# A change to a kernel

A Trainium2 kernel in Tile for eight cores. Each change is traced through the code before it is run; then its result is given, and at the end why.

## The inputs

From the reference program:

~~~python
D_MODEL = 1024
BATCH = 1
SEQ = 1024
DEPTH = 1
SSD_HEADS = 16
SSD_HEAD_DIM = 64
SSD_WIDTH = SSD_HEADS * SSD_HEAD_DIM
SSD_GROUPS = 2
SSD_STATE = 128
CONV_WIDTH = 4
CHUNK = 128
CONV_CH = SSD_WIDTH + 2 * SSD_GROUPS * SSD_STATE
ATT_HEADS = 16
ATT_HEAD_DIM = 64
ATT_WIDTH = ATT_HEADS * ATT_HEAD_DIM
Q_BLOCK = 128
MIX_WIDTH = SSD_WIDTH + ATT_WIDTH
IN_SIZES = (SSD_WIDTH, CONV_CH, SSD_HEADS, ATT_WIDTH, ATT_WIDTH, ATT_WIDTH, ATT_HEADS)
IN_WIDTH = sum(IN_SIZES)
D_FF = 4 * D_MODEL
EPS = 1e-5
kernel_name = "hymba_ssd_fox_sqrelu_block"
_first_inputs = setup_float32
_narrow_inputs = setup_float32
~~~

## The kernel

This version passes the check below.

~~~python
import concourse.bass as bass
import concourse.tile as tile
from concourse import mybir
from concourse.kernels.custom_comms.operand import DstId, remote_transfer
from concourse.libnrt import PhysicalAddress, get_dma_mask_from_physical, logical_to_physical_core_id
from concourse.masks import make_identity
F32 = mybir.dt.float32
BF = mybir.dt.bfloat16
AF = mybir.ActivationFunctionType
OP = mybir.AluOpType
GROUPS = [list(range(8))]
EPS = 1e-5
NEG = -1.0e30
NEARLY = 2
def input_shard_spec():
    eight = ("core_a", "core_b", "hbm")
    return {
        "dt_bias": (None, eight),
        "a_log": (None, eight),
        "d_skip": (None, eight),
        "f_bias": (None, eight),
    }
def arms(tc):
    for arm in tc.SwitchCoreId([mybir.EngineType.Pool], n=128):
        me = arm.logical % 8
        base = arm.logical - me
        ps = logical_to_physical_core_id(arm.logical)
        pas, masks = [], []
        for r in range(8):
            pd = logical_to_physical_core_id(base + r)
            pas.append(PhysicalAddress.from_phys(pd))
            masks.append(get_dma_mask_from_physical(ps, pd))
        yield me, pas, masks
def spread(masks, ranks, per):
    taken, got = 0, {}
    for r in sorted(ranks, key=lambda r: bin(masks[r]).count("1")):
        free = [e for e in range(16) if masks[r] >> e & 1 and not taken >> e & 1][:per]
        assert len(free) == per
        got[r] = sum(1 << e for e in free)
        taken |= got[r]
    return got
def all_to_all(cc, sends):
    for me, pas, masks in arms(cc.tc):
        got = spread(masks, range(8), 2)
        for d, f, sem in sends:
            cc.remote_dma_fused(
                [
                    remote_transfer(
                        dst_ids=[DstId(rid=pas[r].rid, pnc=pas[r].pnc)],
                        dma_engine_mask=got[r], remote_sem=sem.sem, src=f(r), dst=d(me),
                    )
                    for r in range(8)
                ]
            )
def to_die(cc, sends):
    for me, pas, masks in arms(cc.tc):
        peers = range(me - me % 4, me - me % 4 + 4)
        got = spread(masks, peers, 4)
        for d, s, sem in sends:
            cc.remote_dma_fused(
                [
                    remote_transfer(
                        dst_ids=[DstId(rid=pas[r].rid, pnc=pas[r].pnc)],
                        dma_engine_mask=got[r], remote_sem=sem.sem, src=s, dst=d(me % 4),
                    )
                    for r in peers
                ]
            )
def exchange(tc, dst, f, expected_ns):
    with tc.collective(replica_groups=GROUPS, shared_outs=[dst], sems=1) as cc:
        all_to_all(cc, [(lambda me: dst[:, me], f, cc.sems[0])])
        cc.wait_inc(cc.sems[0], 16, acquire=[dst], expected_ns=expected_ns)
def gather_to_zero(tc, dsts, srcs):
    n = len(dsts)
    with tc.collective(replica_groups=GROUPS, shared_outs=dsts, sems=n) as cc:
        for me, pas, masks in arms(tc):
            for i in range(n):
                cc.remote_dma_fused(
                    [
                        remote_transfer(
                            dst_ids=[DstId(rid=pas[0].rid, pnc=pas[0].pnc)],
                            dma_engine_mask=masks[0], remote_sem=cc.sems[i].sem, src=srcs[i], dst=dsts[i][:, me],
                        )
                    ]
                )
            if me == 0:
                total = sum(bin(get_dma_mask_from_physical(pas[r].phys, pas[0].phys)).count("1") for r in range(8))
                for i in range(n):
                    cc.wait_inc(cc.sems[i], total, acquire=[dsts[i]])
SYNC = mybir.DependencyInfo(mybir.DependencyClass.Sync, mybir.DependencyReason.DATA)
ORDER = mybir.DependencyInfo(mybir.DependencyClass.NoSync, mybir.DependencyReason.DATA)
def kernel(tc, ins, outs):
    nc = tc.nc
    out = outs[0]
    pid = nc.sync.partition_id()
    low = nc.sync.snap(pid % 4)
    before_low = nc.sync.snap((low + 7) % 8)
    grp = nc.sync.snap(pid // 4)
    ds = bass.ds
    from contextlib import ExitStack
    def after(inst, *others):
        for o in others:
            tc.add_manual_dep(inst.ins, o.ins.name, SYNC, reason="after")
        return inst
    chain = []
    def load(out, in_, *others, depth=2):
        inst = nc.sync.dma_start(out=out, in_=in_)
        if chain:
            tc.add_manual_dep(inst.ins, chain[-1].ins.name, ORDER, reason="order")
        if len(chain) >= depth:
            after(inst, chain[-depth])
        after(inst, *others)
        chain.append(inst)
        return inst
    es = ExitStack()
    const = es.enter_context(tc.sbuf_pool(name="const", bufs=1))
    wpool = es.enter_context(tc.sbuf_pool(name="wbig", bufs=1))
    psum = es.enter_context(tc.psum_pool(name="psum", bufs=1))
    nbufs = {"a": 2, "b": 2, "c": 2, "s": 2}
    def bank(tag="a"):
        return psum.tile([128, 512], F32, tag=tag, name="bk", bufs=nbufs[tag])
    def bankh(tag="a"):
        return psum.tile([128, 1024], BF, tag=tag, name="bkh", bufs=nbufs[tag])
    es3 = ExitStack()
    p3 = es3.enter_context(tc.sbuf_pool(name="p3", bufs=1))
    es1 = ExitStack()
    p1 = es1.enter_context(tc.sbuf_pool(name="p1", bufs=1, side="right"))
    early = [wpool.tile([128, 4096], BF, name=f"early{i}", tag=f"w_up{i + 4}") for i in range(2)]
    def part(i, o, shape):
        n = 1
        for s in shape:
            n *= s
        ap = early[i][:, o : o + n]
        names = "abc"[: len(shape)]
        return ap.rearrange(f"p ({' '.join(names)}) -> p {' '.join(names)}", **dict(zip(names, shape)))
    xb = p1.tile([128, 2, 1024], BF, name="xb", tag="xb")
    xh = p1.tile([6, 1024], BF, name="xh")
    nc.sync.dma_start(out=xb[:, 0, :], in_=ins["x"][0][ds(low * 128, 128), :])
    nc.sync.dma_start(out=xb[:, 1, :], in_=ins["x"][0][ds(low * 128 + 512, 128), :])
    nc.sync.dma_start(out=xh[0:3, :], in_=ins["x"][0][ds(before_low * 128 + 125, 3), :])
    nc.sync.dma_start(out=xh[3:6, :], in_=ins["x"][0][ds(low * 128 + 509, 3), :])
    rows = const.tile([24, 128], BF, name="rows")
    warm = const.tile([128, 1], F32, name="warm")
    nc.vector.memset(warm[:], 0.0)
    nc.scalar.activation(out=warm[:], in_=warm[:], func=AF.Square)
    for i, n in enumerate(["norm_mix_w", "norm_mlp_w", "ssd_norm_w"]):
        nc.scalar.dma_start(out=rows[8 * i : 8 * i + 8, :], in_=ins[n][0].rearrange("(k p) -> k p", p=128))
    cw = ins["conv_w"][0]
    cb_ = ins["conv_b"]
    taps = const.tile([5, 384], BF, name="taps")
    w_in = ins["w_in"][0].rearrange("(k p) n -> p k n", p=128)
    w_bc = p1.tile([128, 8, 2, 128], BF, name="w_bc")
    for i in range(2):
        nc.sync.dma_start(out=w_bc[:, :, i, :], in_=w_in[:, :, ds(grp * 128 + (2048 + 256 * i), 128)])
    for i, src in enumerate([cw, cb_]):
        nc.sync.dma_start(
            out=taps[4 * i : 5 if i else 4, 0:256].rearrange("t (b p) -> t b p", p=128),
            in_=src[:, 1024:1536].rearrange("t (b g p) -> t b g p", b=2, g=2)[:, :, ds(grp, 1), :].rearrange("t b g p -> t b (g p)"),
        )
    nc.sync.dma_start(out=taps[0:4, 256:384], in_=cw[:, ds(pid * 128, 128)])
    nc.sync.dma_start(out=taps[4:5, 256:384], in_=cb_[:, ds(pid * 128, 128)])
    w_v = part(1, 2112, [8, 132])
    nc.sync.dma_start(out=w_v[:, :, 0:128], in_=w_in[:, :, ds(pid * 128 + 4624, 128)])
    nc.sync.dma_start(out=w_v[:, :, 128:130], in_=w_in[:, :, ds(pid * 2 + 2560, 2)])
    nc.sync.dma_start(out=w_v[:, :, 130:132], in_=w_in[:, :, ds(pid * 2 + 5648, 2)])
    hv = const.tile([128, 3, 2], BF, name="hv")
    dcol = const.tile([128, 1], BF, name="dcol")
    for i, n in enumerate(["dt_bias", "f_bias", "a_log"]):
        nc.sync.dma_start(out=hv[:, i, :], in_=ins[n][0:1, :].to_broadcast([128, 2]))
    for h in range(2):
        nc.sync.dma_start(
            out=dcol[64 * h : 64 * h + 64, :], in_=ins["d_skip"][0:1, h : h + 1].to_broadcast([64, 1])
        )
    offs = {"k": 3600, "q": 2576, "x": 1024, "z": 0}
    w = {n: part(0, 2048 + 1024 * i, [8, 128]) for i, n in enumerate(["k", "q"])}
    for n in ["k", "q"]:
        nc.sync.dma_start(out=w[n][:], in_=w_in[:, :, ds(pid * 128 + offs[n], 128)])
    ident = const.tile([128, 128], BF, name="ident")
    identf = const.tile([128, 128], F32, name="identf")
    make_identity(nc, ident[:])
    make_identity(nc, identf[:])
    maskT = const.tile([128, 128], BF, name="maskT")
    maskN = const.tile([128, 128], BF, name="maskN")
    tri = const.tile([128, 128], F32, name="tri")
    onesf = const.tile([128, 128], F32, name="onesf")
    ones1 = const.tile([128, 1], BF, name="ones1")
    nhalf = const.tile([128, 8], F32, name="nhalf")
    nc.vector.memset(onesf[:], 1.0)
    nc.vector.memset(ones1[:], 1.0)
    nc.vector.memset(nhalf[:], -0.5)
    nc.gpsimd.memset(maskT[:], 0.0)
    nc.gpsimd.memset(maskN[:], 0.0)
    nc.gpsimd.affine_select(out=maskT[:], in_=maskT[:], compare_op=OP.is_ge, fill=NEG, base=0, pattern=[[1, 128]], channel_multiplier=-1)
    nc.gpsimd.affine_select(out=maskN[:], in_=maskN[:], compare_op=OP.is_ge, fill=NEG, base=0, pattern=[[-1, 128]], channel_multiplier=1)
    nc.gpsimd.affine_select(out=tri[:], in_=onesf[:], compare_op=OP.is_ge, fill=0.0, base=0, pattern=[[1, 128]], channel_multiplier=-1)
    steps = const.tile([6, 8], F32, name="steps")
    nc.vector.memset(steps[:], 1.0)
    nc.vector.memset(steps[0:3, 0:1], 0.0)
    nc.vector.memset(steps[0:3, 4:5], 0.0)
    inner = const.tile([6, 1], F32, name="inner")
    pid_v = nc.vector.partition_id()
    nc.vector.tensor_copy(out=inner[:], in_=steps[:, ds(pid_v, 1)])
    ssq = const.tile([128, 4], F32, name="ssq")
    rst = const.tile([128, 4], F32, name="rst")
    xn = p1.tile([128, 2, 1024], BF, name="xn", tag="xn")
    jh = p1.tile([128, 1027], BF, name="jh", tag="ux")
    nc.vector.memset(ssq[:], 1.0)
    nc.vector.tensor_tensor_reduce(
        out=xn[:, 0, :], in0=xb[:, 0, :], in1=xb[:, 0, :], scale=1.0, scalar=0.0, op0=OP.mult, op1=OP.add,
        accum_out=ssq[:, 0:1],
    )
    nc.scalar.activation(out=xn[:, 1, :], in_=xb[:, 1, :], func=AF.Square, accum_out=ssq[:, 1:2])
    def scale(i):
        np_ = 6 if i == 2 else 128
        c = slice(i, i + 1)
        ms = nc.vector.tensor_scalar(
            out=ssq[0:np_, c], in0=ssq[0:np_, c], scalar1=1.0 / 1024, scalar2=EPS, op0=OP.mult, op1=OP.add
        )
        if i == 2:
            tc.add_manual_dep(ms.ins, scaled.ins.name, ORDER, reason="order")
        nc.gpsimd.tensor_tensor(out=rst[0:np_, c], in0=ssq[0:np_, c], in1=nhalf[0:np_, 0:1], op=OP.pow)
        if i < 2:
            return nc.vector.tensor_scalar(
                out=xn[:, i, :], in0=xb[:, i, :], scalar1=rst[:, c], scalar2=None, op0=OP.mult
            )
        return nc.vector.tensor_scalar(
            out=xh[:], in0=xh[:], scalar1=rst[0:6, c], scalar2=inner[:], op0=OP.mult, op1=OP.mult
        )
    scale(0)
    scaled = scale(1)
    cols = const.tile([128, 48], F32, name="cols")
    cps0 = bankh()
    nc.tensor.transpose(cps0[:, 0:24], rows[:], ident[0:24, 0:24])
    nc.vector.tensor_copy(out=cols[:, 0:24], in_=cps0[:, 0:24])
    def tap(b, j):
        return cols[:, 24 + 8 * b + j : 25 + 8 * b + j]
    xTo = part(0, 0, [2, 8, 128])
    xTh = part(1, 0, [8, 2, 132])
    for b in range(2):
        for half in range(2):
            tp = bankh("b")
            for k in range(4):
                kk = half * 4 + k
                nc.tensor.transpose(tp[:, k * 128 : k * 128 + 128], xn[:, b, kk * 128 : kk * 128 + 128], ident[:])
            last_xTo = nc.vector.tensor_tensor(
                out=xTo[:, b, half * 4 : half * 4 + 4, :],
                in0=tp[:, 0:512].rearrange("p (k t) -> p k t", k=4),
                in1=cols[:, half * 4 : half * 4 + 4].unsqueeze(2).to_broadcast([128, 4, 128]),
                op=OP.mult,
            )
        (nc.vector.tensor_copy if b else nc.scalar.copy)(out=xTh[:, :, b, 3:131], in_=xTo[:, b])
    cps1 = bankh()
    for b in range(3):
        nc.tensor.transpose(cps1[:, 8 * b : 8 * b + 5], taps[:, 128 * b : 128 * b + 128], ident[0:5, 0:5])
    nc.vector.tensor_scalar(
        out=cols[:, 24:48].rearrange("p (b j) -> p b j", j=8)[:, :, 0:5],
        in0=cps1[:, 0:24].rearrange("p (b j) -> p b j", j=8)[:, :, 0:5], scalar1=0.5, scalar2=None, op0=OP.mult,
    )
    nc.scalar.activation(out=jh[0:6, 0:1024], in_=xh[:], func=AF.Square, accum_out=ssq[0:6, 2:3])
    scale(2)
    tph = bankh("b")
    for k in range(8):
        nc.tensor.transpose(tph[:, k * 8 : k * 8 + 6], xh[:, k * 128 : k * 128 + 128], ident[0:6, 0:6])
    for b in range(2):
        nc.vector.tensor_tensor(
            out=xTh[:, :, b, 0:3], in0=tph[:, 0:64].rearrange("p (k t) -> p k t", t=8)[:, :, 3 * b : 3 * b + 3],
            in1=cols[:, 0:8].unsqueeze(2).to_broadcast([128, 8, 3]), op=OP.mult,
        )
    BCo = part(1, 3168, [2, 2, 128])
    for i in range(2):
        ps = bank("b")
        for k in range(8):
            nc.tensor.matmul(
                ps[:, 0:264].rearrange("p (b t) -> p b t", t=132)[:, :, 0:131], lhsT=w_bc[:, k, i, :],
                rhs=xTh[:, k, :, 0:131], start=(k == 0), stop=(k == 7),
            )
        pv_ = ps[:, 0:264].rearrange("p (b t) -> p b t", t=132)
        accb = p1.tile([128, 2, 128], F32, name="accb", bufs=2)
        nc.vector.tensor_scalar(
            out=accb[:], in0=pv_[:, :, 0:128], scalar1=tap(i, 0), scalar2=tap(i, 4), op0=OP.mult, op1=OP.add
        )
        for t in range(1, 4):
            nc.vector.scalar_tensor_tensor(
                out=accb[:], in0=pv_[:, :, t : t + 128], scalar=tap(i, t), in1=accb[:], op0=OP.mult, op1=OP.add
            )
        thb = p1.tile([128, 2, 128], F32, name="thb", bufs=1)
        nc.scalar.activation(out=thb[:], in_=accb[:], func=AF.Tanh)
        nc.vector.scalar_tensor_tensor(
            out=BCo[:, :, i, :], in0=thb[:], scalar=1.0, in1=accb[:], op0=OP.add, op1=OP.mult
        )
    def later(inst):
        return after(inst, last_xTo)
    xTg = p1.tile([128, 8, 8, 128], BF, name="xTg")
    BCg = p3.tile([128, 4, 2, 2, 128], BF, name="BCg")
    with tc.collective(replica_groups=GROUPS, shared_outs=[xTg[:], BCg[:]], sems=3, alternate_barrier_sems=True) as cc:
        to_die(
            cc,
            [
                (lambda m: xTg[:, m], xTo[:, 0], cc.sems[0]),
                (lambda m: xTg[:, m + 4], xTo[:, 1], cc.sems[1]),
            ],
        )
        cc.wait_inc(cc.sems[0], 16, acquire=[xTg[:, 0:4]], expected_ns=3100)
        cc.wait_inc(cc.sems[1], 16, acquire=[xTg[:, 4:8]], expected_ns=5600)
        to_die(cc, [(lambda m: BCg[:, m], BCo[:], cc.sems[2])])
        cc.wait_inc(cc.sems[2], 16, acquire=[BCg[:]], expected_ns=3000)
    def proj(n, half, tag):
        ps = bank(tag)
        for k in range(8):
            nc.tensor.matmul(
                ps[:].rearrange("p (s t) -> p s t", t=128), lhsT=w[n][:, k, :], rhs=xTg[:, 4 * half : 4 * half + 4, k, :],
                start=(k == 0), stop=(k == 7),
            )
        return ps
    Va = p3.tile([128, 8, 2, 128], BF, name="Va")
    later(nc.gpsimd.memset(Va[:], 1.0))
    raw = p3.tile([128, 8, 4], F32, name="raw")
    for t0 in (0, 3, 6):
        nt = min(3, 8 - t0)
        vps = bank()
        for t in range(t0, t0 + nt):
            o = (t - t0) * 132
            for k in range(8):
                last_v = nc.tensor.matmul(
                    vps[:, o : o + 132], lhsT=xTg[:, t, k, :], rhs=w_v[:, k, :], start=(k == 0), stop=(k == 7)
                )
                if t == 0 and k == 0:
                    first_v = last_v
        vv = vps[:, 0 : nt * 132].rearrange("p (t c) -> p t c", c=132)
        for h in range(2):
            nc.scalar.copy(out=Va[:, t0 : t0 + nt, h, 64 * h : 64 * h + 64], in_=vv[:, :, 64 * h : 64 * h + 64])
        nc.vector.tensor_copy(out=raw[:, t0 : t0 + nt, :], in_=vv[:, :, 128:132])
    w_xz = p1.tile([128, 2, 8, 128], BF, name="w_xz", tag="w_bc")
    w["x"], w["z"] = w_xz[:, 0], w_xz[:, 1]
    for n in ["x", "z"]:
        load(w[n][:], w_in[:, :, ds(pid * 128 + offs[n], 128)], first_v, depth=4)
    w_ot = [wpool.tile([128, 4, 1024], BF, name=f"w_o{k}") for k in range(4)]
    w_upk = [wpool.tile([128, 4096], BF, name=f"w_up{k}") for k in range(4)]
    wu = ins["w_up"][0].rearrange("(k p) n -> p k n", p=128)
    wo = ins["w_out"][0].rearrange("(k p) n -> p k n", p=128)
    for k in range(4):
        load(w_ot[k][:], wo[:, 4 * k : 4 * k + 4, :], last_v)
    for k in range(4):
        load(w_upk[k][:], wu[:, k, :])
    x_own = const.tile([128, 1024], BF, name="x_own")
    load(x_own[:], ins["x"][0][ds(pid * 128, 128), :])
    wf = const.tile([128, 1024], BF, name="wf")
    load(wf[:], ins["norm_final_w"][:].unsqueeze(0).to_broadcast([128, 1024]))
    diagD = const.tile([128, 128], BF, name="diagD")
    dcolf = const.tile([128, 1], F32, name="dcolf")
    tc.add_manual_dep(nc.vector.tensor_copy(out=dcolf[:], in_=dcol[:]).ins, last_xTo.ins.name, ORDER, reason="order")
    nc.vector.tensor_scalar(out=diagD[:], in0=ident[:], scalar1=dcolf[:], scalar2=None, op0=OP.mult)
    GB = p3.tile([128, 8, 128], BF, name="GB")
    GA = p3.tile([128, 8, 128], BF, name="GA")
    later(nc.gpsimd.memset(GB[:], 0.0))
    later(nc.gpsimd.memset(GA[:], 0.0))
    for h in range(2):
        later(nc.gpsimd.memset(GB[:, :, 32 * h + 3 : 32 * h + 6], 1.0))
        later(nc.gpsimd.memset(GA[:, :, 32 * h : 32 * h + 3], 1.0))
    bias4 = const.tile([128, 4], F32, name="bias4")
    sgn4 = const.tile([128, 4], F32, name="sgn4")
    coef4 = const.tile([128, 4], F32, name="coef4")
    nc.vector.memset(sgn4[:, 0:2], 1.0)
    nc.vector.memset(sgn4[:, 2:4], -1.0)
    b_ = nc.vector.tensor_copy(out=bias4[:, 0:2], in_=hv[:, 0, :])
    tc.add_manual_dep(b_.ins, last_xTo.ins.name, ORDER, reason="order")
    b_ = nc.vector.tensor_scalar(out=bias4[:, 2:4], in0=hv[:, 1, :], scalar1=-1.0, scalar2=None, op0=OP.mult)
    tc.add_manual_dep(b_.ins, last_xTo.ins.name, ORDER, reason="order")
    after(nc.scalar.activation(out=coef4[:, 0:2], in_=hv[:, 2, :], func=AF.Exp), last_xTo)
    nc.vector.tensor_scalar(out=coef4[:, 0:2], in0=coef4[:, 0:2], scalar1=-1.0, scalar2=None, op0=OP.mult)
    nc.vector.memset(coef4[:, 2:4], -1.0)
    def b4(ap):
        return ap.unsqueeze(1).to_broadcast([128, 8, 4])
    sp = p3.tile([128, 8, 4], F32, name="sp")
    uu = p3.tile([128, 8, 4], F32, name="uu")
    nc.vector.tensor_tensor(out=uu[:], in0=raw[:], in1=b4(sgn4[:]), op=OP.mult)
    nc.vector.tensor_tensor(out=uu[:], in0=uu[:], in1=b4(bias4[:]), op=OP.add)
    nc.scalar.activation(out=sp[:], in_=uu[:], func=AF.Abs)
    nc.scalar.activation(out=sp[:], in_=sp[:], func=AF.Exp, scale=-1.0)
    nc.scalar.activation(out=sp[:], in_=sp[:], func=AF.Ln, bias=1.0)
    nc.vector.scalar_tensor_tensor(out=sp[:], in0=uu[:], scalar=0.0, in1=sp[:], op0=OP.max, op1=OP.add)
    la = p3.tile([128, 8, 4], F32, name="la")
    nc.vector.tensor_tensor(out=la[:], in0=sp[:], in1=b4(coef4[:]), op=OP.mult)
    cps = bank("c")
    nc.tensor.matmul(cps[:, 0:32], lhsT=tri[:], rhs=la[:].rearrange("p a b -> p (a b)"), start=True, stop=True)
    nc.tensor.matmul(cps[:, 32:64], lhsT=onesf[:], rhs=la[:].rearrange("p a b -> p (a b)"), start=True, stop=True)
    cf = cps[:, 64:80].rearrange("p (a b) -> p a b", b=2)
    nc.tensor.matmul(cf, lhsT=tri[:], rhs=la[:, :, 2:4], start=True, stop=False, skip_group_check=True)
    pre = [p3.tile([128, 8, 2], F32, name=f"pre{i}") for i in range(3)]
    last = la[:, :, 2:4]
    for i in range(3):
        d = 1 << i
        nc.vector.tensor_copy(out=pre[i][:, 0:d, :], in_=last[:, 0:d, :])
        nc.vector.tensor_tensor(out=pre[i][:, d:8, :], in0=last[:, d:8, :], in1=last[:, 0 : 8 - d, :], op=OP.add)
        last = pre[i]
    nc.tensor.matmul(cf[:, 1:8], lhsT=onesf[:], rhs=last[:, 0:7, :], start=False, stop=True, skip_group_check=True)
    cum4 = p3.tile([128, 8, 4], F32, name="cum4")
    tot = p3.tile([128, 8, 2], F32, name="tot")
    nc.vector.tensor_scalar(out=cum4[:, :, 2:4], in0=cf, scalar1=-1.0, scalar2=None, op0=OP.mult)
    nc.vector.tensor_copy(out=cum4[:, :, 0:2], in_=cps[:, 0:32].rearrange("p (a b) -> p a b", b=4)[:, :, 0:2])
    nc.vector.tensor_copy(out=tot[:], in_=cps[:, 32:64].rearrange("p (a b) -> p a b", b=4)[:, :, 0:2])
    hml = p3.tile([128, 4, 8, 3], BF, name="hml")
    res = p3.tile([128, 4, 8], F32, name="res")
    src = cum4[:].rearrange("p a b -> p b a")
    for t in range(3):
        nc.vector.tensor_copy(out=hml[:, :, :, t], in_=src)
        if t < 2:
            nc.vector.tensor_tensor(out=res[:], in0=src, in1=hml[:, :, :, t], op=OP.subtract)
            src = res[:]
    nc.vector.tensor_copy(out=GB[:, :, 64:67], in_=hml[:, 2])
    nc.vector.tensor_copy(out=GA[:, :, 64:67], in_=hml[:, 3])
    for h in range(2):
        nc.vector.tensor_copy(out=GB[:, :, 32 * h : 32 * h + 3], in_=hml[:, h])
        nc.vector.tensor_scalar(
            out=GA[:, :, 32 * h + 3 : 32 * h + 6], in0=hml[:, h], scalar1=-1.0, scalar2=None, op0=OP.mult
        )
    dec = p3.tile([128, 8, 2], F32, name="dec")
    nc.scalar.activation(out=dec[:], in_=tot[:], func=AF.Exp)
    wst = p3.tile([128, 8, 2], F32, name="wst")
    nc.vector.tensor_tensor(out=wst[:], in0=tot[:], in1=cum4[:, :, 0:2], op=OP.subtract)
    nc.scalar.activation(out=wst[:], in_=wst[:], func=AF.Exp)
    Qh = [p3.tile([128, 1024], BF, name=f"Q{h}") for h in range(2)]
    Kh = [p3.tile([128, 1024], BF, name=f"K{h}") for h in range(2)]
    bias = [64, 0]
    aux = [96, 32]
    for h in range(2):
        o = 64 - 64 * h
        later(nc.gpsimd.memset(Qh[h][o : o + 64, :], 0.0))
        later(nc.gpsimd.memset(Kh[h][o : o + 64, :], 0.0))
        later(nc.gpsimd.memset(Kh[h][aux[h] : aux[h] + 1, :], 1.0))
        later(nc.gpsimd.memset(Qh[h][bias[h] : bias[h] + 3, :], 1.0))
    tgb = bankh("a")
    tga = bankh("a")
    for c in range(8):
        nc.tensor.transpose(tgb[:, c * 128 : c * 128 + 128], GB[:, c, :], ident[:])
        nc.tensor.transpose(tga[:, c * 128 : c * 128 + 128], GA[:, c, :], ident[:])
    nc.scalar.copy(out=Kh[0][64:67, :], in_=tgb[64:67, :])
    nc.vector.tensor_copy(out=Kh[1][0:3, :], in_=tga[64:67, :])
    gB = p3.tile([38, 1024], BF, name="gB")
    gA = p3.tile([38, 1024], BF, name="gA")
    nc.vector.tensor_copy(out=gB[:], in_=tgb[0:38, :])
    nc.vector.tensor_copy(out=gA[:], in_=tga[0:38, :])
    for half in range(2):
        sl = slice(half * 512, half * 512 + 512)
        ps = proj("k", half, "b")
        for h in range(2):
            nc.scalar.copy(out=Kh[h][64 * h : 64 * h + 64, sl], in_=ps[64 * h : 64 * h + 64, :])
        ps = proj("q", half, "s")
        for h in range(2):
            nc.scalar.mul(out=Qh[h][64 * h : 64 * h + 64, sl], in_=ps[64 * h : 64 * h + 64, :], mul=0.125)
    w_upk += [wpool.tile([128, 4096], BF, name=f"w_up{k}", tag=f"w_up{k}") for k in (4, 5)]
    for k in (4, 5):
        load(w_upk[k][:], wu[:, k, :])
    mx = [p3.tile([128, 8, 2], F32, name=f"mx{h}") for h in range(2)]
    negm = [p3.tile([128, 8], BF, name=f"negm{h}") for h in range(2)]
    def first_pass(half):
        for i in range(half * 4, half * 4 + 4):
            n = (i + 1) * 128
            for kc in range(0, n, 512):
                kw = min(512, n - kc)
                last = kc + kw == n
                for h in range(2):
                    bk = bank("s" if h and half == 0 else "a")
                    nc.tensor.matmul(
                        bk[:, 0:kw], lhsT=Qh[h][:, i * 128 : i * 128 + 128], rhs=Kh[h][:, kc : kc + kw],
                        start=True, stop=not last, skip_group_check=True,
                    )
                    if last:
                        nc.tensor.matmul(
                            bk[:, kw - 128 : kw], lhsT=ident[:], rhs=maskN[:], start=False, stop=True, skip_group_check=True
                        )
                    nc.vector.tensor_reduce(
                        out=negm[h][:, i : i + 1] if half == 0 else mx[h][:, i, kc // 512 : kc // 512 + 1],
                        in_=bk[:, 0:kw], axis=mybir.AxisListType.X, op=OP.max, negate=True,
                    )
        for h in range(2):
            if half == 1:
                nc.vector.tensor_tensor(out=negm[h][:, 4:8], in0=mx[h][:, 4:8, 0], in1=mx[h][:, 4:8, 1], op=OP.min)
            mps = bank()
            for c in range(4):
                nc.tensor.matmul(
                    mps[:, c * 128 : c * 128 + 128],
                    lhsT=negm[h][:, half * 4 + c : half * 4 + c + 1].to_broadcast([128, 128]),
                    rhs=ident[:], start=True, stop=True,
                )
            a = aux[h]
            nc.scalar.copy(out=Qh[h][a : a + 1, half * 512 : half * 512 + 512], in_=mps[a : a + 1, :])
    first_pass(0)
    xsT = p3.tile([128, 1024], BF, name="xsT")
    u_x = p1.tile([128, 1027], BF, name="u_x", tag="ux")
    nc.gpsimd.memset(u_x[:, 0:3], 0.0)
    for half in range(2):
        ps = proj("x", half, "b")
        nc.scalar.copy(out=u_x[:, 3 + half * 512 : 515 + half * 512], in_=ps[:])
    thx = p1.tile([128, 1024], F32, name="thx", tag="xb")
    uhx = p1.tile([128, 1024], F32, name="uhx", tag="xn")
    diagx = p1.tile([128, 4, 128], BF, name="diagx")
    for t in range(4):
        nc.gpsimd.tensor_scalar(out=diagx[:, t, :], in0=ident[:], scalar1=tap(2, t), scalar2=None, op0=OP.mult)
    for half in range(2):
        o = half * 512
        cvp = bank("b")
        for t in range(4):
            nc.tensor.matmul(
                cvp[:], lhsT=diagx[:, t, :], rhs=u_x[:, o + t : o + t + 512], start=(t == 0), stop=(t == 3)
            )
        th = thx[:, o : o + 512]
        uh = uhx[:, o : o + 512]
        nc.scalar.activation(out=th, in_=cvp[:], func=AF.Tanh, bias=tap(2, 4))
        nc.scalar.activation(out=uh, in_=cvp[:], func=AF.Identity, bias=tap(2, 4))
        nc.vector.scalar_tensor_tensor(
            out=xsT[:, o : o + 512], in0=th, scalar=1.0, in1=uh, op0=OP.add, op1=OP.mult
        )
    Mh = [p3.tile([128, 1024], BF, name=f"M{h}") for h in range(2)]
    CE = [p3.tile([128, 1024], BF, name=f"CE{h}") for h in range(2)]
    for half in range(2):
        sl = slice(half * 512, half * 512 + 512)
        cbp = bank("b")
        for c in range(4):
            nc.tensor.matmul(
                cbp[:, c * 128 : c * 128 + 128], lhsT=BCg[:, c, half, 0, :], rhs=BCg[:, c, half, 1, :], start=True, stop=True
            )
        cbs = p3.tile([128, 512], F32, name="cbs", bufs=2)
        nc.scalar.copy(out=cbs[:], in_=cbp[:])
        for h in range(2):
            o = 32 * h
            dps = bank("c")
            nc.tensor.matmul(dps[:], lhsT=gA[o : o + 3, 0:128], rhs=gB[o : o + 3, sl], start=True, stop=True)
            E2 = p3.tile([128, 512], BF, name="E2", bufs=2)
            nc.scalar.activation(out=E2[:], in_=dps[:], func=AF.Exp)
            nc.gpsimd.tensor_tensor(
                out=CE[h][:, sl].rearrange("p (a b) -> p a b", b=128), in0=E2[:].rearrange("p (a b) -> p a b", b=128),
                in1=BCg[:, :, half, 1, :], op=OP.mult,
            )
            dps = bank("c")
            nc.tensor.matmul(
                dps[:].rearrange("p (a b) -> p a b", b=128), lhsT=ident[:], rhs=maskT[:].unsqueeze(1).to_broadcast([128, 4, 128]),
                start=True, stop=False, skip_group_check=True,
            )
            for c in range(4):
                s = slice(half * 512 + c * 128, half * 512 + c * 128 + 128)
                nc.tensor.matmul(
                    dps[:, c * 128 : c * 128 + 128], lhsT=gA[o : o + 6, s], rhs=gB[o : o + 6, s],
                    start=False, stop=(c == 3), skip_group_check=True,
                )
            L = p3.tile([128, 512], F32, name="L", tag="f5", bufs=3)
            nc.scalar.activation(out=L[:], in_=dps[:], func=AF.Exp)
            nc.gpsimd.tensor_tensor(out=Mh[h][:, sl], in0=cbs[:], in1=L[:], op=OP.mult)
    first_pass(1)
    tpx = bankh("b")
    tpb = bankh("b")
    for c in range(8):
        s = slice(c * 128, c * 128 + 128)
        nc.tensor.transpose(tpx[:, s], xsT[:, s], ident[:])
        nc.tensor.transpose(tpb[:, s], BCg[:, c % 4, c // 4, 0, :], ident[:])
    xdt = p3.tile([128, 1024], BF, name="xdt", tag="xdt")
    xw = p3.tile([128, 1024], BF, name="xw", tag="xw")
    Bk = p3.tile([128, 1024], BF, name="Bk")
    def v16(ap):
        return ap.rearrange("p (a b) -> p a b", b=64)
    def b16(ap):
        return ap.rearrange("p a b -> p (a b)").unsqueeze(2).to_broadcast([128, 16, 64])
    dtc = p3.tile([128, 8, 2], F32, name="dtc")
    nc.vector.tensor_copy(out=dtc[:], in_=sp[:, :, 0:2])
    nc.vector.tensor_tensor(out=v16(xdt[:]), in0=v16(tpx[:]), in1=b16(dtc[:]), op=OP.mult)
    nc.gpsimd.tensor_tensor(out=v16(xw[:]), in0=v16(xdt[:]), in1=b16(wst[:]), op=OP.mult)
    nc.scalar.copy(out=Bk[:], in_=tpb[:])
    prev = p3.tile([128, 8, 128], BF, name="prev")
    nc.vector.memset(prev[:, 0, :], 0.0)
    Hs = None
    for half in range(2):
        sps = bank("b")
        for c in range(4):
            s = slice((half * 4 + c) * 128, (half * 4 + c) * 128 + 128)
            nc.tensor.matmul(sps[:, c * 128 : c * 128 + 128], lhsT=Bk[:, s], rhs=xw[:, s], start=True, stop=True)
        for c in range(4):
            cc = half * 4 + c
            if cc == 7:
                break
            Hn = p3.tile([128, 128], F32, name="H", bufs=8)
            if Hs is None:
                nc.vector.tensor_copy(out=Hn[:], in_=sps[:, 0:128])
            else:
                for h in range(2):
                    hs = slice(64 * h, 64 * h + 64)
                    nc.vector.scalar_tensor_tensor(
                        out=Hn[:, hs], in0=Hs[:, hs], scalar=dec[:, cc, h : h + 1],
                        in1=sps[:, c * 128 + 64 * h : c * 128 + 64 * h + 64], op0=OP.mult, op1=OP.add,
                    )
            nc.gpsimd.tensor_copy(out=prev[:, cc + 1, :], in_=Hn[:])
            Hs = Hn
    yatt = p3.tile([128, 8, 128], BF, name="yatt")
    rsum = p3.tile([128, 1024], F32, name="rsum")
    last_pv, last_gps = [None], [None]
    def second_pass(half, hook=None):
        nk = half * 4 + 4
        acc_o = [bank("c") for _ in range(2)]
        todo = []
        def pv():
            j, h, pt, q0, qw = todo.pop(0)
            last_pv[0] = nc.tensor.matmul(
                acc_o[h][:, q0 - half * 512 : 512], lhsT=Va[:, j, h, :], rhs=pt[:, 0:qw],
                start=(j == 0), stop=(j == nk - 1), skip_group_check=True,
            )
        for j in range(nk):
            if hook and j == 7:
                hook()
            q0 = max(j * 128, half * 512)
            qw = half * 512 + 512 - q0
            diag = j * 128 >= half * 512
            for h in range(2):
                sps = bank("s")
                mm = nc.tensor.matmul(
                    sps[:, 0:qw], lhsT=Kh[h][:, j * 128 : j * 128 + 128], rhs=Qh[h][:, q0 : q0 + qw],
                    start=True, stop=not diag, skip_group_check=True,
                )
                if diag:
                    nc.tensor.matmul(
                        sps[:, 0:128], lhsT=ident[:], rhs=maskT[:], start=False, stop=True, skip_group_check=True
                    )
                pt = p3.tile([128, 512], BF, name="pt", bufs=3)
                nc.scalar.activation(out=pt[:, 0:qw], in_=sps[:, 0:qw], func=AF.Exp)
                todo.append((j, h, pt, q0, qw))
                if len(todo) > 2:
                    pv()
        while todo:
            pv()
        for h in range(2):
            hp = slice(64 * h, 64 * h + 64)
            so = 64 - 64 * h
            e = nc.vector.tensor_copy if half and h else nc.scalar.copy
            y_ = e(out=yatt[hp, half * 4 : half * 4 + 4, :].rearrange("p a b -> p (a b)"), in_=acc_o[h][hp, :])
            e = nc.scalar.copy if not half or h else nc.vector.tensor_copy
            r_ = e(out=rsum[so : so + 1, half * 512 : half * 512 + 512], in_=acc_o[h][so : so + 1, :])
    second_pass(0)
    sz = p3.tile([128, 1024], BF, name="sz")
    for half in range(2):
        ps = proj("z", half, "b")
        th = p3.tile([128, 512], F32, name="th", tag="f5", bufs=3)
        nc.scalar.activation(out=th[:], in_=ps[:], func=AF.Tanh, scale=0.5)
        nc.vector.scalar_tensor_tensor(
            out=sz[:, half * 512 : half * 512 + 512], in0=th[:], scalar=1.0, in1=ps[:], op0=OP.add, op1=OP.mult
        )
    es1.close()
    p5a = es.enter_context(tc.sbuf_pool(name="p5a", bufs=1, side="right", reuse_waits="tile"))
    wd = ins["w_down"][0].rearrange("(k p) n -> p k n", p=128)
    w_upk += [p5a.tile([128, 4096], BF, name=f"w_up{k}") for k in range(6, 8)]
    load(w_upk[6][:], wu[:, 6, :])
    w_dn = [p5a.tile([128, 4, 1024], BF, name=f"w_dn{i}") for i in range(NEARLY)]
    yssd = p3.tile([128, 8, 128], BF, name="yssd")
    for half in range(2):
        sl = slice(half * 512, half * 512 + 512)
        yd = bank("b")
        nc.tensor.matmul(yd[:], lhsT=diagD[:], rhs=xsT[:, sl], start=True, stop=False, skip_group_check=True)
        for c in range(4):
            cc = half * 4 + c
            s = slice(cc * 128, cc * 128 + 128)
            o = slice(c * 128, c * 128 + 128)
            for h in range(2):
                hs = slice(64 * h, 64 * h + 64)
                nc.tensor.matmul(
                    yd[hs, o], lhsT=xdt[:, cc * 128 + 64 * h : cc * 128 + 64 * h + 64], rhs=Mh[h][:, s],
                    start=False, stop=False, skip_group_check=True,
                )
                nc.tensor.matmul(
                    yd[hs, o], lhsT=prev[:, cc, hs], rhs=CE[h][:, s], start=False, stop=(c == 3), skip_group_check=True,
                )
        nc.vector.scalar_tensor_tensor(
            out=yssd[:, half * 4 : half * 4 + 4, :].rearrange("p a b -> p (a b)"), in0=yd[:], scalar=0.5, in1=sz[:, sl],
            op0=OP.mult, op1=OP.mult,
        )
    Yg = [wpool.tile([128, 8, 128], BF, name=f"Yg{i}") for i in range(2)]
    exchange(tc, Yg[0], lambda r: yssd[:, r], 600)
    rgc = p3.tile([128, 2], F32, name="rgc")
    def ssd_norm():
        sq = p3.tile([128, 8, 128], BF, name="sq", tag="xdt")
        nc.vector.tensor_tensor(out=sq[:], in0=Yg[0][:], in1=Yg[0][:], op=OP.mult)
        gps = bank("b")
        for g in range(2):
            for s in range(4):
                mm = nc.tensor.matmul(gps[:, g : g + 1], lhsT=sq[:, g * 4 + s, :], rhs=ones1[:], start=(s == 0), stop=(s == 3))
        last_gps[0] = mm
        ms = nc.vector.tensor_scalar(out=rgc[:], in0=gps[:, 0:2], scalar1=1.0 / 512, scalar2=EPS, op0=OP.mult, op1=OP.add)
        nc.gpsimd.tensor_tensor(out=rgc[:], in0=rgc[:], in1=nhalf[:, 0:2], op=OP.pow)
        return ms
    sel = p3.tile([16, 8, 128], BF, name="sel")
    nc.gpsimd.memset(sel[:], 1.0)
    nc.gpsimd.affine_select(
        out=sel[:], in_=sel[:], compare_op=OP.is_ge, fill=0.0, base=0, pattern=[[128, 8], [1, 128]], channel_multiplier=-64
    )
    nc.gpsimd.affine_select(
        out=sel[:], in_=sel[:], compare_op=OP.is_ge, fill=0.0, base=63, pattern=[[-128, 8], [-1, 128]], channel_multiplier=64
    )
    with tc.manual_schedule(engines={mybir.EngineType.PE, mybir.EngineType.DVE}):
        second_pass(1, ssd_norm)
        hps = [bank() for _ in range(2)]
        def h_out(d):
            return hps[d // 4][:, (d % 4) * 128 : (d % 4) * 128 + 128]
        for d in range(8):
            nc.tensor.matmul(
                h_out(d), lhsT=x_own[:, d * 128 : d * 128 + 128], rhs=ident[:], start=(d % 4 == 0), stop=False, skip_group_check=True
            )
        gbc = bank("b")
        for g in range(2):
            nc.tensor.transpose(gbc[:, g * 128 : g * 128 + 128], rgc[:, g : g + 1].to_broadcast([128, 128]), identf[:])
        Ys = p3.tile([128, 8, 128], BF, name="Ys", tag="xw")
        for s in range(8):
            nc.vector.scalar_tensor_tensor(
                out=Ys[:, s, :], in0=Yg[0][:, s, :], scalar=cols[:, 16 + s : 17 + s], in1=gbc[:, s // 4 * 128 : s // 4 * 128 + 128],
                op0=OP.mult, op1=OP.mult,
            )
        rs = wpool.tile([16, 128], F32, name="rs")
        with tc.collective(replica_groups=GROUPS, shared_outs=[Yg[1][:], rs[:]], sems=1) as cc:
            all_to_all(
                cc,
                [
                    (lambda me: rs[2 * me : 2 * me + 1, :], lambda r: rsum[64:65, 128 * r : 128 * r + 128], cc.sems[0]),
                    (lambda me: rs[2 * me + 1 : 2 * me + 2, :], lambda r: rsum[0:1, 128 * r : 128 * r + 128], cc.sems[0]),
                    (lambda me: Yg[1][:, me], lambda r: yatt[:, r], cc.sems[0]),
                ],
            )
            cc.wait_inc(cc.sems[0], 48, acquire=[Yg[1][:], rs[:]], expected_ns=2500)
        for s in range(8):
            for d in range(8):
                nc.tensor.matmul(
                    h_out(d), lhsT=w_ot[s // 4][:, s % 4, d * 128 : d * 128 + 128], rhs=Ys[:, s, :],
                    start=False, stop=False, skip_group_check=True,
                )
        rcp = p3.tile([16, 128], F32, name="rcp")
        rhl = p3.tile([16, 2, 128], BF, name="rhl")
        got_att = nc.vector.reciprocal(out=rcp[:], in_=rs[:])
        load(w_upk[7][:], wu[:, 7, :], got_att)
        for i in range(NEARLY):
            load(w_dn[i][:], wd[:, 4 * i : 4 * i + 4, :])
        nc.vector.tensor_copy(out=rhl[:, 0, :], in_=rcp[:])
        nc.vector.tensor_tensor(out=rhl[:, 1, :], in0=rcp[:], in1=rhl[:, 0, :], op=OP.subtract)
        Ya = p3.tile([128, 8, 128], BF, name="Ya", tag="xdt")
        for q in range(2):
            rps = bank("c")
            for s in range(4):
                for part in range(2):
                    nc.tensor.matmul(
                        rps[:, s * 128 : s * 128 + 128], lhsT=sel[:, 4 * q + s, :], rhs=rhl[:, part, :],
                        start=(part == 0), stop=(part == 1),
                    )
            nc.vector.tensor_tensor(
                out=Ya[:, 4 * q : 4 * q + 4, :], in0=Yg[1][:, 4 * q : 4 * q + 4, :],
                in1=rps[:].rearrange("p (a b) -> p a b", b=128), op=OP.mult,
            )
    es3.close()
    p5 = es.enter_context(tc.sbuf_pool(name="p5", bufs=1, reuse_waits="tile"))
    w_dn += [p5.tile([128, 4, 1024], BF, name=f"w_dn{i}") for i in range(NEARLY, 8)]
    hT = p5.tile([128, 8, 128], BF, name="hT")
    hb = p5.tile([128, 8, 128], BF, name="hb")
    hq = p5.tile([128, 8, 128], BF, name="hq")
    with tc.manual_schedule(engines={mybir.EngineType.PE, mybir.EngineType.DVE}):
        def att_out(s, ds_):
            for d in ds_:
                mm = nc.tensor.matmul(
                    h_out(d), lhsT=w_ot[2 + s // 4][:, s % 4, d * 128 : d * 128 + 128], rhs=Ya[:, s, :], start=False, stop=(s == 7),
                    skip_group_check=True,
                )
            return mm
        for n in range(2):
            for s in range(8):
                att_mm = att_out(s, range(4 * n, 4 * n + 4))
            pv = hps[n][:].rearrange("p (a b) -> p a b", b=128)
            k4 = slice(4 * n, 4 * n + 4)
            nc.vector.tensor_tensor(
                out=hT[:, k4, :], in0=pv, in1=cols[:, 8 + 4 * n : 12 + 4 * n].unsqueeze(2).to_broadcast([128, 4, 128]),
                op=OP.mult,
            )
            nc.scalar.copy(out=hb[:, k4, :], in_=pv)
            nc.scalar.activation(out=hq[:, k4, :], in_=pv, func=AF.Square)
        for i in range(NEARLY, 8):
            load(w_dn[i][:], wd[:, 4 * i : 4 * i + 4, :], att_mm)
    uT = p5.tile([128, 32, 128], BF, name="uT")
    def up_part(ups, fb, ks):
        for f in range(4):
            ff = fb * 4 + f
            for k in ks:
                nc.tensor.matmul(
                    ups[:, f * 128 : f * 128 + 128], lhsT=w_upk[k][:, ff * 128 : ff * 128 + 128], rhs=hT[:, k, :],
                    start=(k == 0 and f == 0), stop=(k == 7), skip_group_check=True,
                )
    def up_out(ups, fb):
        rl = p5.tile([128, 512], BF, name="rl", bufs=2)
        nc.scalar.activation(out=rl[:], in_=ups[:], func=AF.Relu)
        nc.vector.tensor_tensor(
            out=uT[:, fb * 4 : fb * 4 + 4, :].rearrange("p a b -> p (a b)"), in0=rl[:], in1=rl[:], op=OP.mult
        )
    first = [bank("b") for _ in range(2)]
    for fb in range(2):
        up_part(first[fb], fb, range(4))
    for fb in range(2):
        up_part(first[fb], fb, range(4, 8))
        up_out(first[fb], fb)
    h1 = p5.tile([128, 1024], F32, name="h1")
    s2 = p5.tile([128, 4], F32, name="s2")
    for fb in range(2, 8):
        ups = bank("b")
        up_part(ups, fb, range(8))
        up_out(ups, fb)
        if fb == 2:
            tph = bankh("s")
            for d in range(8):
                nc.tensor.transpose(tph[:, d * 128 : d * 128 + 128], hb[:, d, :], ident[:])
            nc.scalar.copy(out=h1[:], in_=tph[:])
            sps = bank("s")
            for d in range(8):
                nc.tensor.matmul(sps[:, 0:1], lhsT=hq[:, d, :], rhs=ones1[:], start=(d == 0), stop=(d == 7))
            nc.vector.tensor_scalar(
                out=s2[:, 1:2], in0=sps[:, 0:1], scalar1=1.0 / 1024, scalar2=EPS, op0=OP.mult, op1=OP.add
            )
            nc.vector.reciprocal(out=s2[:, 2:3], in_=s2[:, 1:2])
    h2 = p5.tile([128, 1024], F32, name="h2")
    sf = p5.tile([128, 6], F32, name="sf")
    jk = p5.tile([128, 1024], BF, name="jk")
    hw = p5.tile([128, 512], F32, name="hw")
    for i, c in enumerate([slice(0, 512), slice(512, 896), slice(896, 1024)]):
        n = c.stop - c.start
        dp = bank("c")
        for f in range(32):
            nc.tensor.matmul(dp[:, 0:n], lhsT=uT[:, f, :], rhs=w_dn[f // 4][:, f % 4, c], start=(f == 0), stop=(f == 31))
        nc.vector.scalar_tensor_tensor(
            out=h2[:, c], in0=dp[:, 0:n], scalar=s2[:, 2:3], in1=h1[:, c], op0=OP.mult, op1=OP.add
        )
        nc.scalar.activation(out=jk[:, c], in_=h2[:, c], func=AF.Square, accum_out=sf[:, i : i + 1])
        if i == 0:
            nc.gpsimd.tensor_tensor(out=hw[:], in0=h2[:, c], in1=wf[:, c], op=OP.mult)
        if i == 1:
            nc.vector.tensor_tensor(out=sf[:, 3:4], in0=sf[:, 0:1], in1=sf[:, 1:2], op=OP.add)
            nc.vector.tensor_scalar(
                out=sf[:, 3:4], in0=sf[:, 3:4], scalar1=1.0 / 1024, scalar2=EPS, op0=OP.mult, op1=OP.add
            )
    nc.vector.scalar_tensor_tensor(
        out=sf[:, 4:5], in0=sf[:, 2:3], scalar=1.0 / 1024, in1=sf[:, 3:4], op0=OP.mult, op1=OP.add
    )
    nc.gpsimd.tensor_tensor(out=sf[:, 5:6], in0=sf[:, 4:5], in1=nhalf[:, 0:1], op=OP.pow)
    every = [wpool.tile([128, 8, 256], BF, name=f"every{i}", tag=f"w_o{i}") for i in range(4)]
    obs = []
    for i in range(4):
        ob = p5.tile([128, 256], BF, name=f"ob{i}")
        c = slice(256 * i, 256 * i + 256)
        if i < 2:
            nc.scalar.activation(out=ob[:], in_=hw[:, c], func=AF.Copy, scale=sf[:, 5:6])
        else:
            nc.vector.scalar_tensor_tensor(
                out=ob[:], in0=h2[:, c], scalar=sf[:, 5:6], in1=wf[:, c], op0=OP.mult, op1=OP.mult
            )
        obs.append(ob)
    order = [0, 2, 1, 3]
    gather_to_zero(tc, [every[i][:] for i in order], [obs[i][:] for i in order])
    with tc.If(pid == 0):
        for i in order:
            nc.sync.dma_start(
                out=out[0].rearrange("(r p) d -> p r d", p=128)[:, :, 256 * i : 256 * i + 256], in_=every[i][:]
            )
    es.close()
~~~

## The check

Each version is built for the chip and then run in the instruction-level simulator with its race detector on. The run must end, and the outputs must be finite and agree with the reference within bounds. A version can fail by a data race, a semaphore race, a deadlock, NaN or inf, wrong values, a read of memory that it has not written, or a refusal by the build. The simulator fills memory that was never written with NaN and refuses most reads of bytes that still belong to an earlier tile. Tile gives a tile its slot at its first write; tiles of one tag take their slots in the order in which the code first writes them, while other ready work may be reordered; a deadlock over slots is found when the kernel is built.

## Change 1, to the kernel above

~~~diff
--- before.py
+++ after.py
@@ -589,8 +589,7 @@
                     )
             nc.gpsimd.tensor_copy(out=prev[:, cc + 1, :], in_=Hn[:])
             Hs = Hn
-    yatt = p3.tile([128, 8, 128], BF, name="yatt")
-    rsum = p3.tile([128, 1024], F32, name="rsum")
+    yatt = [p3.tile([128, 8, 128], BF, name=f"yatt{h}") for h in range(2)]
     last_pv, last_gps = [None], [None]
     def second_pass(half, hook=None):
         nk = half * 4 + 4
@@ -626,12 +625,9 @@
         while todo:
             pv()
         for h in range(2):
-            hp = slice(64 * h, 64 * h + 64)
-            so = 64 - 64 * h
             e = nc.vector.tensor_copy if half and h else nc.scalar.copy
-            y_ = e(out=yatt[hp, half * 4 : half * 4 + 4, :].rearrange("p a b -> p (a b)"), in_=acc_o[h][hp, :])
-            e = nc.scalar.copy if not half or h else nc.vector.tensor_copy
-            r_ = e(out=rsum[so : so + 1, half * 512 : half * 512 + 512], in_=acc_o[h][so : so + 1, :])
+            rows = slice(0, 128 if h else 65)
+            e(out=yatt[h][rows, half * 4 : half * 4 + 4, :].rearrange("p a b -> p (a b)"), in_=acc_o[h][rows, :])
     second_pass(0)
     sz = p3.tile([128, 1024], BF, name="sz")
     for half in range(2):
@@ -683,14 +679,6 @@
         ms = nc.vector.tensor_scalar(out=rgc[:], in0=gps[:, 0:2], scalar1=1.0 / 512, scalar2=EPS, op0=OP.mult, op1=OP.add)
         nc.gpsimd.tensor_tensor(out=rgc[:], in0=rgc[:], in1=nhalf[:, 0:2], op=OP.pow)
         return ms
-    sel = p3.tile([16, 8, 128], BF, name="sel")
-    nc.gpsimd.memset(sel[:], 1.0)
-    nc.gpsimd.affine_select(
-        out=sel[:], in_=sel[:], compare_op=OP.is_ge, fill=0.0, base=0, pattern=[[128, 8], [1, 128]], channel_multiplier=-64
-    )
-    nc.gpsimd.affine_select(
-        out=sel[:], in_=sel[:], compare_op=OP.is_ge, fill=0.0, base=63, pattern=[[-128, 8], [-1, 128]], channel_multiplier=64
-    )
     with tc.manual_schedule(engines={mybir.EngineType.PE, mybir.EngineType.DVE}):
         second_pass(1, ssd_norm)
         hps = [bank() for _ in range(2)]
@@ -709,44 +697,47 @@
                 out=Ys[:, s, :], in0=Yg[0][:, s, :], scalar=cols[:, 16 + s : 17 + s], in1=gbc[:, s // 4 * 128 : s // 4 * 128 + 128],
                 op0=OP.mult, op1=OP.mult,
             )
-        rs = wpool.tile([16, 128], F32, name="rs")
+        rs = wpool.tile([16, 128], BF, name="rs")
         with tc.collective(replica_groups=GROUPS, shared_outs=[Yg[1][:], rs[:]], sems=1) as cc:
             all_to_all(
                 cc,
                 [
-                    (lambda me: rs[2 * me : 2 * me + 1, :], lambda r: rsum[64:65, 128 * r : 128 * r + 128], cc.sems[0]),
-                    (lambda me: rs[2 * me + 1 : 2 * me + 2, :], lambda r: rsum[0:1, 128 * r : 128 * r + 128], cc.sems[0]),
-                    (lambda me: Yg[1][:, me], lambda r: yatt[:, r], cc.sems[0]),
+                    (lambda me: Yg[1][0:64, me], lambda r: yatt[0][0:64, r], cc.sems[0]),
+                    (lambda me: rs[2 * me : 2 * me + 1, :], lambda r: yatt[0][64:65, r], cc.sems[0]),
+                    (lambda me: rs[2 * me + 1 : 2 * me + 2, :], lambda r: yatt[1][0:1, r], cc.sems[0]),
+                    (lambda me: Yg[1][64:128, me], lambda r: yatt[1][64:128, r], cc.sems[0]),
                 ],
             )
-            cc.wait_inc(cc.sems[0], 48, acquire=[Yg[1][:], rs[:]], expected_ns=2500)
-        for s in range(8):
-            for d in range(8):
-                nc.tensor.matmul(
-                    h_out(d), lhsT=w_ot[s // 4][:, s % 4, d * 128 : d * 128 + 128], rhs=Ys[:, s, :],
-                    start=False, stop=False, skip_group_check=True,
-                )
-        rcp = p3.tile([16, 128], F32, name="rcp")
-        rhl = p3.tile([16, 2, 128], BF, name="rhl")
-        got_att = nc.vector.reciprocal(out=rcp[:], in_=rs[:])
+            cc.wait_inc(cc.sems[0], 64, acquire=[Yg[1][:], rs[:]], expected_ns=2500)
+        def ssd_out(ss):
+            for s in ss:
+                for d in range(8):
+                    nc.tensor.matmul(
+                        h_out(d), lhsT=w_ot[s // 4][:, s % 4, d * 128 : d * 128 + 128], rhs=Ys[:, s, :],
+                        start=False, stop=False, skip_group_check=True,
+                    )
+        ssd_out(range(5))
+        rst = bank("s")
+        nc.tensor.matmul(rst[:, 0:16], lhsT=rs[:], rhs=ident[0:16, 0:16], start=True, stop=True)
+        ssd_out([5])
+        rcp = p3.tile([128, 16], F32, name="rcp")
+        got_att = nc.vector.reciprocal(out=rcp[:], in_=rst[:, 0:16])
         load(w_upk[7][:], wu[:, 7, :], got_att)
         for i in range(NEARLY):
             load(w_dn[i][:], wd[:, 4 * i : 4 * i + 4, :])
-        nc.vector.tensor_copy(out=rhl[:, 0, :], in_=rcp[:])
-        nc.vector.tensor_tensor(out=rhl[:, 1, :], in0=rcp[:], in1=rhl[:, 0, :], op=OP.subtract)
         Ya = p3.tile([128, 8, 128], BF, name="Ya", tag="xdt")
+        rps = [bank("c") for q in range(2)]
         for q in range(2):
-            rps = bank("c")
             for s in range(4):
-                for part in range(2):
-                    nc.tensor.matmul(
-                        rps[:, s * 128 : s * 128 + 128], lhsT=sel[:, 4 * q + s, :], rhs=rhl[:, part, :],
-                        start=(part == 0), stop=(part == 1),
-                    )
+                hh = 8 * q + 2 * s
+                nc.tensor.transpose(
+                    rps[q][:, s * 128 : s * 128 + 128], rcp[:, hh : hh + 2].unsqueeze(2).to_broadcast([128, 2, 64]), identf[:]
+                )
             nc.vector.tensor_tensor(
                 out=Ya[:, 4 * q : 4 * q + 4, :], in0=Yg[1][:, 4 * q : 4 * q + 4, :],
-                in1=rps[:].rearrange("p (a b) -> p a b", b=128), op=OP.mult,
-            )
+                in1=rps[q][:].rearrange("p (a b) -> p a b", b=128), op=OP.mult,
+            )
+            ssd_out([6 + q])
     es3.close()
     p5 = es.enter_context(tc.sbuf_pool(name="p5", bufs=1, reuse_waits="tile"))
     w_dn += [p5.tile([128, 4, 1024], BF, name=f"w_dn{i}") for i in range(NEARLY, 8)]
@@ -764,9 +755,13 @@
         for n in range(2):
             for s in range(8):
                 att_mm = att_out(s, range(4 * n, 4 * n + 4))
+                if s == 0:
+                    mm1 = att_mm
             pv = hps[n][:].rearrange("p (a b) -> p a b", b=128)
             k4 = slice(4 * n, 4 * n + 4)
-            nc.vector.tensor_tensor(
+            if n == 1:
+                tc.add_manual_dep(mm1.ins, h_.ins.name, ORDER, reason="order")
+            h_ = nc.vector.tensor_tensor(
                 out=hT[:, k4, :], in0=pv, in1=cols[:, 8 + 4 * n : 12 + 4 * n].unsqueeze(2).to_broadcast([128, 4, 128]),
                 op=OP.mult,
             )
~~~

### Trace

1. The diff, hunk by hunk.
 - `yatt` becomes two bf16 tiles `yatt0`, `yatt1` of [128, 8, 128] in p3; `rsum` (F32, 1024 columns) goes.
 - `second_pass` ends with one copy per head: rows 0:65 for h=0, 0:128 for h=1.
 - `sel` and its Pool instructions go.
 - `rs` becomes bf16. The all-to-all has four sends, and the wait rises from 48 to 64.
 - `ssd_out` splits the SSD output matmuls into s = 0..4, 5, 6 and 7. A new `rst` in tag "s" takes `rs` transposed by a matmul. `rcp` becomes [128, 16], `rhl` goes, and `rps` becomes two tag "c" banks filled by transposes.
 - `mm1` and `h_` carry a new ORDER edge in the attention output loop.

2. Are the rows that the sends read the right ones? `Va` is set to 1.0, then columns `64 * h : 64 * h + 64` of head h receive V. With `lhsT=Va[:, j, h, :]`, `acc_o[0]` holds outputs on 0..63 and the row sum on 64..127. `acc_o[1]` holds the row sum on 0..63 and outputs on 64..127. The copies write `yatt[0]` rows 0..64 and `yatt[1]` rows 0..127. The sends read `yatt[0][0:64]`, `yatt[0][64:65]`, `yatt[1][0:1]` and `yatt[1][64:128]`, all written in that range. Rows 65..127 of `yatt[0]` stay unwritten and no line reads them. Half 0 writes blocks 0..3 and half 1 writes 4..7, so every `yatt[h][.., r]` exists for r = 0..7.

3. Are the copies legal? Each has one PSUM input starting at partition 0 and an SBUF output starting at partition 0. Head 1 of half 1 goes to VectorE, the rest to ScalarE. `rows` is assigned inside `second_pass`, so it is local there; the outer `rows` was already consumed by the first transpose.

4. Semaphore arithmetic. `spread(masks, range(8), 2)` gives two engines per destination. Each core receives 8 senders × 2 = 16 per send. Three sends gave 48; four give 64, and the wait is 64. No intermediate value is waited on, so the Trainium skill's warning that a partial count tells nothing about which bytes have landed does not bite. Shapes: `Yg[1][0:64, me]` against `yatt[0][0:64, r]` is [64, 128] on both sides. `rs[2*me : 2*me+1, :]` against `yatt[0][64:65, r]` is [1, 128], bf16 on both sides. The upper half is [64, 128] again. Together the sends fill all of `Yg[1]` over me = 0..7 and rs rows 0..15, with no byte written twice. `acquire` names both tiles.

5. Could the smaller storage break space? p3 loses `rsum` (4096 B), `sel` (2048 B) and `rhl` (512 B) per partition, gains one 2048 B tile, and `rcp` shrinks. `rs` shrinks too. No growth.

6. `rst = bank("s")` rebinds the name that the closure `scale` uses. Does a later `scale` call read a PSUM bank by mistake? `scale(0)`, `scale(1)` and `scale(2)` all ran during tracing, long before the rebinding. No later call exists.

7. The new matmul: `lhsT=rs[:]` is [16, 128] bf16 and `rhs=ident[0:16, 0:16]` is bf16, so the output is [128, 16] F32 with `rst[t, n] = rs[n, t]`. Both operands start at partition 0. The write is 64 B per partition inside one bank, with start set. Tag "s" has two slots; their last users are the `sps` tiles of `second_pass(1)`, released by Exp reads that do not depend on `rst`. The next "s" tile is `tph` after fb == 2, behind the `rcp` read. No slot cycle.

8. Could the manual PE and DVE order deadlock? PE: second pass, x_own, gbc, SSD 0..4, rst, SSD 5, transposes q=0, SSD 6, transposes q=1, SSD 7. DVE: `sq` and the first write of `rgc` in `ssd_norm`, the yatt copy, eight Ys, reciprocal, Ya q=0, Ya q=1. SSD 0..4 needs Ys, which needs gbc, earlier on PE. The rst matmul needs the collective, whose sources are copies depending only on the second pass. Reciprocal needs rst; the transposes need reciprocal; each Ya needs its transposes. Peers need only the same earlier work to send. Every edge points backwards in both streams.

9. Tag "c": both `rps` tiles are requested before use, but slots come at first write. The two `acc_o` of half 1 are released by the yatt copies, before the collective that `rcp` waits on. Two tiles, two slots. Each rps bank takes four transposes into columns 0, 128, 256 and 384. The Trainium skill's PSUM page says that `first_mm` clears bits and not data, and that transposes packed into one bank are fine because nothing accumulates.

10. Transpose operands: for q=0, s=0, hh = 0; for q=0, s=3, hh = 6; for q=1, s=3, hh = 14. `rcp[:, hh:hh+2]` broadcast to [128, 2, 64] has 128 columns, column m being head hh + m // 64. The output is `rps[q][m, s*128+t] = 1/sum` for head 2(4q+s) + m // 64 at token t. rs row 2·me+h is head h of core me, and Yg[1] block me has head h on partitions 64h onward. The indices agree. Input, identity and output are all F32, as the trn2 rule on transposes writing the input dtype wants. Is the three-dimensional data operand with a zero step accepted? The partitions come from dim 0 and the later dims are element steps, so the hardware form is legal. A shape check inside the builder's `transpose` is not printed, which leaves a small doubt.

11. The multiply for Ya has one SBUF and one PSUM tensor input, both starting at partition 0. Reciprocal reads PSUM and writes F32 SBUF. Ya shares tag "xdt" with `sq`, whose readers finished before gbc, so its slot is free.

12. Are the SSD blocks all summed once? `ssd_out(range(5))`, `[5]`, then `[6 + q]` for q = 0, 1 give 0..7 once each. They keep start False on the "a" banks opened by x_own, and no other matmul uses start on those banks in between. The new start flags land in "s" and "c" banks.

13. Precision: the sum is now rounded to bf16, a relative error of about 2^-9, the size of the rounding already carried by yatt. The reciprocal stays F32 and its transpose does not narrow. This should not exceed a bound fit for a bf16 kernel, although the bound is not printed.

14. The ORDER edge: at n == 1, `mm1` is the last matmul of s=0 for d=4..7, and `h_` is still the hT multiply of n=0, because the rebinding comes after. `h_` needs only n=0 matmuls and was traced before mm1, so no cycle. The edge crosses from DVE to PE and is NoSync; it protects no data, as mm1 writes `hps[1]` and `h_` reads `hps[0]`. How the builder treats a cross-engine NoSync edge is not printed.

15. Uses of removed names: `sel`, `rsum`, `rhl` and `so` have no remaining reader. `got_att` still gates the `w_upk[7]` load.

16. Weighing: no race, missing writer, count error or cycle was found. The riskiest new access is the head-pair broadcast transpose from `rcp`, closed by `hh = 8 * q + 2 * s` matching the rs row order. Remaining doubt is a builder check on its three-dimensional operand, or on the cross-engine edge. The forecast is a pass.

Verdict before the run: it passes the check (chance of passing: 82 in 100).

### Result

The version was refused by the build.

~~~text
AssertionError: matmul: the stationary operand (lhsT) lowers to [[16, 128], [1, 2], [0, 64]], which must be a [K, M] pattern with exactly one free dimension (got 3 dims including the partition dim); slice or rearrange lhsT so its free dims merge (the compiler back end: "RHS AP can only have one free dimension")
~~~

## Trying a fix

The message rejects the stationary operand [[16, 128], [1, 2], [0, 64]]: partition step 16 over 128 partitions, two columns at step 1, each repeated 64 times at step 0. That is `rcp[:, hh : hh + 2].unsqueeze(2).to_broadcast([128, 2, 64])`, the data operand of the new transpose into `rps[q]`. Steps 1 and 0 cannot merge into one free dimension. Step 10 doubted this operand but called its hardware form legal. The one-column broadcast of `rgc` for `gbc` has one free dimension and stays. A repair that keeps all eight transposes must give 128 columns at one step, head `hh` in the first 64 and `hh + 1` in the rest. Writing the 64 copies in the reciprocal keeps all eight transposes and full-bank outputs; splitting by head would double them.

~~~diff
--- before.py
+++ after.py
@@ -721,6 +721,6 @@
         nc.tensor.matmul(rst[:, 0:16], lhsT=rs[:], rhs=ident[0:16, 0:16], start=True, stop=True)
         ssd_out([5])
-        rcp = p3.tile([128, 16], F32, name="rcp")
-        got_att = nc.vector.reciprocal(out=rcp[:], in_=rst[:, 0:16])
+        rcp = p3.tile([128, 16, 64], F32, name="rcp")
+        got_att = nc.vector.reciprocal(out=rcp[:], in_=rst[:, 0:16].unsqueeze(2).to_broadcast([128, 16, 64]))
         load(w_upk[7][:], wu[:, 7, :], got_att)
         for i in range(NEARLY):
@@ -732,5 +732,5 @@
                 hh = 8 * q + 2 * s
                 nc.tensor.transpose(
-                    rps[q][:, s * 128 : s * 128 + 128], rcp[:, hh : hh + 2].unsqueeze(2).to_broadcast([128, 2, 64]), identf[:]
+                    rps[q][:, s * 128 : s * 128 + 128], rcp[:, hh : hh + 2, :].rearrange("p a b -> p (a b)"), identf[:]
                 )
             nc.vector.tensor_tensor(
~~~

The two head blocks now lie side by side, so each lhsT is 128 columns at step 1, in the same head order. `rcp` takes 4096 bytes per partition; with the second `yatt` p3 gains 6144, against 7168 for the old `rsum`, `sel`, `rhl` and `rcp`. Broadcast input to the reciprocal is a read with step 0. The main risk is a fault hidden so far, such as the cross-engine ORDER edge or the bf16 sums. Chance of passing: 83 in 100.

The patched version deadlocked.

~~~text
concourse.bass_interp.DeadlockException: Deadlock detected!
Tile every2_2746 (needed by I-2756, InstRemoteDMABroadcastHostgenTriggerAnt from kernel.py::75) is waiting for a slot of tag 'w_o2' of pool 'wbig' (bufs=1); all of that tag's slots are held by w_o2_758.
Tile every3_2747 (needed by I-2756, InstRemoteDMABroadcastHostgenTriggerAnt from kernel.py::75) is waiting for a slot of tag 'w_o3' of pool 'wbig' (bufs=1); all of that tag's slots are held by w_o3_759.
If the tiles on a line above must be live at the same time, raise bufs= for their tag or give some of them another tag.
Core 0, ins I-2226, BassTilePoolBoundary (release boundary of pool p3) from kernel.py::741 deadlocked waiting for instruction I-2283, InstMatmult from kernel.py::750 to complete in instruction I-2226
[cut]
~~~

### A second try, on top of the first

The run shows the first fault gone: the build accepted the transposes, and a deadlock that the refusal hid now appears. The release boundary of p3, I-2226, waits for matmul I-2283, likely an n=1 matmul of `att_out`. All of `att_out` reads `Ya`, a p3 tile. The new ORDER edge holds `mm1`, and the PE matmuls behind it, until `h_` of n=0; `h_` first writes `hT` in p5, which takes p3's space after the boundary. That closes the cycle; the `every2` and `every3` lines likely follow from it, as `w_o2` and `w_o3` are read by those matmuls. Step 14 overlooked this. To keep the edge, `Ya` must leave p3. `Yg0` in wpool has its size, and its readers end with `Ys`, before `Ya` is written.

~~~diff
--- before.py
+++ after.py
@@ -726,5 +726,5 @@
         for i in range(NEARLY):
             load(w_dn[i][:], wd[:, 4 * i : 4 * i + 4, :])
-        Ya = p3.tile([128, 8, 128], BF, name="Ya", tag="xdt")
+        Ya = wpool.tile([128, 8, 128], BF, name="Ya", tag="Yg0")
         rps = [bank("c") for q in range(2)]
         for q in range(2):
~~~

No p3 tile is then read after `es3.close()`, so the boundary waits only for work before `att_out`, and `h_` can precede `mm1`. The `Yg0` slot frees once `sq` and `Ys` are computed, earlier in the VectorE order; the peers' writes to it were already counted by the exchange. wpool does not grow. What remains is a cycle in the cut part of the message, or a value bound stretched by the bf16 sums. Chance of passing: 86 in 100.

The patched version passed the check.

The run confirms both patches together: the build accepts the stationary operands, and the deadlock is gone; the patched version was not run on a chip. This cures both faults for the check and keeps the ORDER edge. It gives up the 16-column `rcp`, now 1024 columns. The printed message places I-2283 only at the matmul of `att_out`; which of these matmuls it is and what it waits for is inferred, because the rest of the message is cut. The second patch moves only `Ya` out of p3, and its pass bears the inference out. The second try said that `Ya` must leave p3 to keep the edge, which is too strong: giving `hT` the `Yg0` slot instead is another place to mend.

## Why change 1 failed

The rule that decides the first fault is the builder's own and stands in the message: a stationary operand has exactly one free dimension. Before the change `lhsT=sel[:, 4 * q + s, :]` obeyed it, with 128 adjacent columns.

The second fault has another rule. The release boundary of a closed pool waits for every use of its tiles, those traced after `es3.close()` included, as the line on I-2226 shows. That the write of `hT` in p5 waits in turn for p3's space is inferred: the lines that would show it are cut, and the effect of `reuse_waits="tile"` on p5 is not printed. Before the change the `att_out` matmuls read `Ya` late as well, but none of them waited for a write to a p5 tile, so the boundary could clear and `hT` could follow. An order edge from a p5 write to such a reader takes that freedom away, although it protects no data.

On the chip nothing of this is met, since the build refuses the changed version.

On a chip. The build refuses this version, so no program exists and nothing reaches a chip.

The trace in hindsight. Step 10 asked "Is the three-dimensional data operand with a zero step accepted?" and answered that "the hardware form is legal", because partitions come from dim 0. That rule says where partitions lie, not how many free dimensions a stationary operand may have. The printed code gave a hint: the broadcast stationary operands from `rgc` and `negm` repeat one column, while a pattern of several dimensions stands as a moving operand, as in `rhs=maskT[:].unsqueeze(1).to_broadcast([128, 4, 128])`. Step 16 named the doubt and still forecast a pass.

Step 14 went wrong too. "`h_` needs only n=0 matmuls" leaves out the space of its output: `hT` is a p5 tile, and p5 opens after `es3.close()`. Asking which p3 tile is still read behind `mm1` would have led to `rhs=Ya[:, s, :]`. The step took the trace order of `h_` and `mm1` as proof against a cycle, but a pool boundary can wait for instructions traced after it.

The order that step 8 gives up to the last `Ya` multiply holds; it stops short of the attention output loop.

To carry over. When a change gives a transpose or matmul a sliced and broadcast stationary operand, write out its step and count pairs and check that the free dimensions merge into one. When it adds an order edge, count among the needs of the earlier instruction the space of its output tile, with every late use of the tiles of the closed pool that held that space.
